# A change to a kernel

A Trainium2 kernel in Tile. Each change is traced through the code before it is run; then its result is given, and at the end why.

## The inputs

From the reference program:

~~~python
D_MODEL = 2048
BATCH = 1
SEQ = 256
DEPTH = 1
N_MIXERS = 2
GRID_W = 64
N_HEADS = 16
HEAD_DIM = D_MODEL // N_HEADS
WIN_H_MAX = 8
WIN_W = 16
CONV_WIDTH = 31
D_FF = 4 * D_MODEL
N_CONV_LAYERS = (DEPTH + N_MIXERS - 1) // N_MIXERS
N_NA_LAYERS = DEPTH // N_MIXERS
NORM_EPS = 1e-5
CHUNK = 64
HEAD_DIM_2 = 128
N_HEADS_SB = 8
N_HEADS_FOX = 8
W_SB = N_HEADS_SB * HEAD_DIM_2
W_FOX = N_HEADS_FOX * HEAD_DIM_2
MIX_WIDTH = W_SB + W_FOX
IN_COLS = 3 * W_SB + 3 * W_FOX + N_HEADS_FOX
D_FF_2 = 4 * D_MODEL
Q_BLOCK = 128
EPS = 1e-6
_drawn_inputs = setup_inputs
def setup_inputs(seed=0):
    out = dict(first_inputs(seed))
    for name, value in second_inputs(seed + 1).items():
        if name != "x":
            out[name + "_2"] = value
    return out
def setup_inputs(seed=0):
    import zlib
    import numpy as np
    out = dict(_drawn_inputs(seed))
    spreads = {}
    factors = {'norm_mix_g': 3.879,
     'norm_ffn_g': 2.925,
     'conv_b_pw1': 3.34,
     'conv_ln_g': 3.372,
     'conv_ln_b': 3.562,
     'conv_b_dw': 5.631,
     'conv_b_pw2': 5.415}
    for name, (base, spread) in spreads.items():
        noise = np.random.default_rng([zlib.crc32(name.encode()), seed]).standard_normal(out[name].shape)
        drawn = base * np.exp(spread * noise) if base else spread * noise
        out[name] = __import__('jax').numpy.asarray(drawn.astype(out[name].dtype))
    for name, factor in factors.items():
        out[name] = (out[name] * factor).astype(out[name].dtype)
    return out
~~~

## The kernel

This version passes the check below. Parts that the changes do not touch are left out, as marked.

~~~python
from contextlib import ExitStack
import concourse.bass as bass
import concourse.tile as tile
from concourse import mybir
from concourse._compat import with_exitstack
from concourse.masks import make_identity
F32 = mybir.dt.float32
F32R = mybir.dt.float32r
AF = mybir.ActivationFunctionType
ALU = mybir.AluOpType
AX = mybir.AxisListType
PSUM = bass.MemoryType.PSUM
P = 128
T = 256
D = 2048
FF = 8192
KT = 31
PAD = 15
NB = 16
HD = 128
# ... lines 21 to 27 stand in the diff
@with_exitstack
def kernel_body(
    ctx, tc, x, norm_mix_g, norm_ffn_g, final_norm_g, w_pw1, b_pw1, w_dw, b_dw,
    ln_g, ln_b, w_pw2, b_pw2, ffn_up, ffn_down, g_attn, w_in, b_f, g_out_sb,
    g_out_fox, w_out, g_mlp, w_up2, w_down2, g_final, out,
):
    nc = tc.nc
    x, out = x[0], out[0]
    norm_mix_g, norm_ffn_g, g_attn, g_mlp = (a[0] for a in (norm_mix_g, norm_ffn_g, g_attn, g_mlp))
    w_pw1, b_pw1, w_dw, b_dw, ln_g, ln_b, w_pw2, b_pw2 = (
        a[0] for a in (w_pw1, b_pw1, w_dw, b_dw, ln_g, ln_b, w_pw2, b_pw2))
    ffn_up, ffn_down, w_in, w_out, w_up2, w_down2 = (
        a[0] for a in (ffn_up, ffn_down, w_in, w_out, w_up2, w_down2))
    g_out_sb, g_out_fox = g_out_sb[0], g_out_fox[0]
    const = ctx.enter_context(tc.tile_pool(name="const", bufs=1))
    wpool = ctx.enter_context(tc.tile_pool(name="wpool", bufs=3))
    xpool = ctx.enter_context(tc.tile_pool(name="xpool", bufs=7))
    work = ctx.enter_context(tc.tile_pool(name="work", bufs=6))
    small = ctx.enter_context(tc.tile_pool(name="small", bufs=2))
    psum = ctx.enter_context(tc.tile_pool(name="psum", bufs=2, space=PSUM))
    def ps2(shape, name):
        return psum.tile(shape, F32, tag="ps2", name=name, bufs=2)
    def ps1(shape, name):
        return psum.tile(shape, F32, tag="ps1", name=name, bufs=4)
    def wk(shape, name):
        return work.tile(shape, F32, tag="wk", name=name)
    def xt_tile(name):
        return xpool.tile([P, 4, 2, T], F32R, tag="xt", name=name)
    state = {}
    ident = const.tile([P, P], F32, name="ident")
    ones = const.tile([P, P], F32, name="ones")
    ones_c = const.tile([P, P], F32, name="ones_c")
# ... lines 60 to 62 left out
    col = const.tile([P, 4], F32, name="col")
    vt = const.tile([P, 176], F32, name="vt")
    wd = const.tile([P, NB, 32], F32, name="wd")
    bf16c = const.tile([16, 1], F32, name="bf16c")
    gcomb = const.tile([P, NB], F32, name="gcomb")
    res = const.tile([P, 2, D], F32, name="res")
    one_c, eps1_c, eps2_c, zero_c = (col[:, i:i + 1] for i in range(4))
    G_MIX, G_FFN, G_ATTN, G_MLP, G_FIN, B_DW, LN_G, LN_B = (16 * i for i in range(8))
    B_PW1, G_SB, G_FOX = 128, 160, 168
    def vcol(base, i):
        return vt[:, base + i:base + i + 1]
    def bcast_rows(v, name):
        t = xpool.tile([P, D], F32, tag="xt", name=name)
        nc.scalar.dma_start(out=t, in_=bass.AP(tensor=v.tensor, offset=v.offset, ap=[[0, P], [1, D]]))
        return t
# ... lines 78 to 81 left out
    def load(i):
        srcs, lo = steps[i][0]
        raw = wpool.tile([P, D], F32, tag="raw", name=f"raw{i}")
# ... lines 85 to 89 left out
    def split(i):
        srcs, eng = steps[i][0]
        raw = raws.pop(i)
# ... lines 93 to 100 left out
    def defer(n, fn):
        pending.append([n, fn])
# ... lines 103 to 132 left out
    mm = nc.tensor.matmul
# ... lines 134 to 136 left out
    def transpose_chunk(src, h, c, gain, dst):
        pt = ps1([P, 4, P], f"pt{h}{c}")
        for k in range(4):
            nc.tensor.transpose(pt[:, k, :], src[:, k * P:(k + 1) * P], ident)
        xf = wk([P, 4, P], "xf")
        g = gain[:, 4 * c:4 * c + 4].unsqueeze(2).to_broadcast([P, 4, P])
        nc.vector.tensor_tensor(out=xf, in0=pt, in1=g, op=ALU.mult)
        split_act(xf, dst[:, :, 0, h * P:(h + 1) * P], dst[:, :, 1, h * P:(h + 1) * P])
    def newton(r, a, t):
        nc.vector.tensor_tensor(out=t, in0=r, in1=r, op=ALU.mult)
        nc.vector.tensor_tensor(out=t, in0=t, in1=a, op=ALU.mult)
        nc.vector.tensor_scalar(out=t, in0=t, scalar1=-0.5, scalar2=1.5, op0=ALU.mult, op1=ALU.add)
        nc.vector.tensor_tensor(out=r, in0=r, in1=t, op=ALU.mult)
    def rstd_of(ss, eps, name):
        a = small.tile([P, 2], F32, tag="rs_a", name="rs_a")
        t = small.tile([P, 2], F32, tag="rs_t", name="rs_t")
        r = small.tile([P, 2], F32, tag=name, name=name)
        nc.vector.tensor_reduce(out=a, in_=ss, axis=AX.X, op=ALU.add)
        nc.vector.tensor_scalar(out=a, in0=a, scalar1=1.0 / D, scalar2=eps, op0=ALU.mult, op1=ALU.add)
        nc.scalar.activation(out=t, in_=a, func=AF.Ln)
        nc.scalar.activation(out=r, in_=t, func=AF.Exp, scale=-0.5)
        newton(r, a, t)
        return r
    def sumsq(ss, h, c):
        junk = wk([P, 512], "junk")
        nc.scalar.activation(out=junk, in_=res[:, h, c * 512:(c + 1) * 512], func=AF.Square,
                             accum_out=ss[:, h, c:c + 1])
    def new_ss(name):
        return small.tile([P, 2, 4], F32, tag="ss", name=name, bufs=2)
    def ws_unit(ps, hi, lo, xt, kq, m0=0, nm=4):
        for m in range(nm):
            for k in range(4):
                wh, wl = hi[:, k, m * P:(m + 1) * P], lo[:, k, m * P:(m + 1) * P]
                o = ps[m]
                last = kq == 3 and k == 3
                if last:
                    mm(o[:, 0:T], wl, xt[:, k, 0, :], start=False, stop=False, skip_group_check=True)
                mm(o, wh, xt[:, k, :, :], start=(kq == 0 and k == 0), stop=last)
                if not last:
                    mm(o[:, 0:T], wl, xt[:, k, 0, :], start=False, stop=False, skip_group_check=True)
    def xs_unit(ps, hi, lo, xt, first, last):
        for h in range(2):
            tok = slice(h * P, (h + 1) * P)
            for k in range(4):
                xh, xl = xt[:, k, 0, tok], xt[:, k, 1, tok]
                mm(ps[h], xh, hi[:, k, :], start=(first and k == 0), stop=False)
                mm(ps[h], xh, lo[:, k, :], start=False, stop=False)
# ... lines 184 to 241 stand in the diff
        for b in (0, 2):
            nc.gpsimd.affine_select(out=fmask[:, b, :], in_=fmask[:, b, :], pattern=[[-1, P]],
                                    compare_op=ALU.is_ge, fill=NEG, base=0, channel_multiplier=1)
            nc.gpsimd.affine_select(out=smask[:, b, :], in_=smask[:, b, :], pattern=[[1, P]],
# ... lines 246 to 253 stand in the diff
    s_bc = p1.tile([P, T], F32, name="s_bc")
    delta = p1.tile([P, T], F32, name="delta")
    lnr = p1.tile([P, T], F32, name="lnr")
# ... lines 257 to 277 stand in the diff
    def stats(xs, last=False):
        sq = wk([P, T], "sq")
        nc.scalar.activation(out=sq, in_=xs, func=AF.Square)
        if not last:
            nc.gpsimd.tensor_tensor(out=acc1, in0=acc1, in1=xs, op=ALU.add)
            nc.gpsimd.tensor_tensor(out=acc2, in0=acc2, in1=sq, op=ALU.add)
# ... lines 284 to 338 stand in the diff
                                  (acc2, state.pop(("sq", 14)), state.pop(("sq", 15))))):
            for j, rr in enumerate(rows):
                mm(e[:, i, :], ones_c, rr, start=(j == 0), stop=(j == 2))
        nc.scalar.copy(delta, e[:, 0, :])
        a, t = wk([P, T], "ln_a"), wk([P, T], "ln_t")
        nc.vector.tensor_tensor(out=t, in0=delta, in1=delta, op=ALU.mult)
        nc.vector.scalar_tensor_tensor(out=a, in0=e[:, 1, :], scalar=EPS1, in1=t, op0=ALU.add, op1=ALU.subtract)
        nc.scalar.activation(out=t, in_=a, func=AF.Ln)
        nc.scalar.activation(out=lnr, in_=t, func=AF.Exp, scale=-0.5)
        newton(lnr, a, t)
        ys = [xt_tile(f"y{q}") for q in range(4)]
        for cb in range(NB):
            t = wk([P, T], "ln_x")
            nc.vector.tensor_tensor(out=t, in0=xs_t[:, cb, :], in1=delta, op=ALU.subtract)
            nc.vector.tensor_tensor(out=t, in0=t, in1=lnr, op=ALU.mult)
            y = wk([P, T], "ln_y")
            nc.scalar.activation(out=y, in_=t, func=AF.Silu, bias=vcol(LN_B, cb), scale=vcol(LN_G, cb))
            split_act(y, ys[cb // 4][:, cb % 4, 0, :], ys[cb // 4][:, cb % 4, 1, :])
        state["y"] = ys
    def stage1_group(gi):
        cbs = groups[gi]
        if len(cbs) == 2:
            for kq in range(4):
                c0 = cbs[0] * P
# ... lines 363 to 371 stand in the diff
                            wh, wl = hi[:, k, m * P:(m + 1) * P], lo[:, k, m * P:(m + 1) * P]
                            first = kq == 0 and k == 0
                            last = kq == 3 and k == 3
                            mm(ps[:, m, :], wh, xt[:, k, 0, :], start=first and m % 2 == 0, stop=False,
                               skip_group_check=True)
                            mm(ps[:, m, :], wh, xt[:, k, 1, :], start=False, stop=False, skip_group_check=True)
                            mm(ps[:, m, :], wl, xt[:, k, 0, :], start=False, stop=last, skip_group_check=True)
                    if kq == 3:
                        glu(gi, ps)
                        defer(2, lambda: conv(gi))
                step(unit, fn)
        else:
            for kq in range(2):
                c0 = cbs[0] * P
                unit = ([(8, 256, 0, w_pw1[kq * 1024:(kq + 1) * 1024, c0:c0 + P]),
                         (8, 256, P, w_pw1[kq * 1024:(kq + 1) * 1024, D + c0:D + c0 + P])], "p")
                def fn(hi, lo, kq=kq):
                    if kq == 0:
                        state["pw1"] = ps2([P, 4, T], f"pw1_{gi}")
                        state["dg", gi] = diags(gi)
                    ps = state["pw1"]
                    for m in range(2):
                        for k in range(8):
                            xt = state["xa"][(kq * 8 + k) // 4]
                            wh, wl = hi[:, k, m * P:(m + 1) * P], lo[:, k, m * P:(m + 1) * P]
                            o = ps[:, 2 * m, :]
                            mm(o, wh, xt[:, k % 4, 0, :], start=(kq == 0 and k == 0), stop=False)
                            mm(o, wh, xt[:, k % 4, 1, :], start=False, stop=False)
                            mm(o, wl, xt[:, k % 4, 0, :], start=False, stop=(kq == 1 and k == 7))
                    if kq == 1:
                        glu(gi, ps)
                        if gi == 7:
                            defer(1, lambda: conv(gi))
# ... lines 405 to 408 left out
    def post_chunk(c, ss, gain, xts, delay):
        for h in range(2):
            sumsq(ss, h, c)
        def tr():
            xt = xt_tile("xn")
# ... lines 414 to 419 left out
    def pw2():
        def evac(ps, c):
# ... lines 422 to 428 left out
            if c == 3:
                r = rstd_of(state["ss"], EPS1, "r1")
                r2 = small.tile([P, 2], F32, tag="rsq", name="rsq1")
# ... lines 432 to 435 left out
        for q, c in order:
            def fn(hi, lo, q=q, c=c):
# ... lines 438 to 443 left out
                ps = state["pp", c]
# ... lines 445 to 448 left out
    def ffn(w_u, w_d, tail):
        NG = FF // 512
        def up(g):
            for kq in range(4):
                def fn(hi, lo, kq=kq):
# ... lines 454 to 457 left out
                    if kq == 3:
                        act = xt_tile("act")
                        for i in range(2):
                            ps = pss[i]
# ... lines 462 to 469 left out
        def down(g):
            for c in range(4):
                def fn(hi, lo, c=c):
                    ps = [ps1([P, 512], f"dn{h}") for h in range(2)]
                    xs_unit(ps, hi, lo, state["act", g], True, True)
                    for h in range(2):
                        r = res[:, h, c * 512:(c + 1) * 512]
                        nc.vector.scalar_tensor_tensor(out=r, in0=ps[h], scalar=state["rsq"][:, h:h + 1], in1=r,
                                                       op0=ALU.mult, op1=ALU.add)
                    if g == NG - 1:
                        tail(c)
                    if c == 3:
                        state.pop(("act", g))
                step(unit_std(w_d, g * 512, c * 512), fn)
        up(0)
        for g in range(NG):
            if g + 1 < NG:
                up(g + 1)
            down(g)
    def ffn1_tail(c):
        if c == 0:
            state["ss"] = new_ss("ss2")
            state["xt"] = []
            nc.vector.tensor_tensor(out=gcomb, in0=vt[:, G_FIN:G_FIN + 16], in1=vt[:, G_ATTN:G_ATTN + 16], op=ALU.mult)
            state["row"] = bcast_rows(final_norm_g, "gfin1")
        post_chunk(c, state["ss"], gcomb, state["xt"], 1)
        if c == 3:
            state["r1"] = rstd_of(state["ss"], EPS1, "r1")
            state["after"] = second_norm
    def second_norm():
        r1, rowbc = state["r1"], state.pop("row")
        ss = new_ss("ss3")
        for c in range(4):
            for h in range(2):
                r = res[:, h, c * 512:(c + 1) * 512]
# ... lines 505 to 523 stand in the diff
        state["ap"] = ap
        wf = ap.tile([P, NB, 8], F32, name="wf")
        nc.scalar.dma_start(out=wf, in_=w_in[:, 6144:6152].rearrange("(k p) c -> p k c", p=P))
        state["wf"] = wf
    def forget_gate():
        ap, wf = state["ap"], state["wf"]
        pf = ps1([P, T], "pf")
        for kb in range(NB):
            rep = ap.tile([P, 16, 8], F32, tag="wfr", name="wfr", bufs=2)
            nc.vector.tensor_copy(rep, wf[:, kb, :].unsqueeze(1).to_broadcast([P, 16, 8]))
            wh = ap.tile([P, P], F32R, tag="wfh", name="wfh", bufs=2)
            wl = ap.tile([P, P], F32R, tag="wfl", name="wfl", bufs=2)
            split_act(rep.rearrange("p a b -> p (a b)"), wh, wl)
            xt = state["xt"][kb // 4]
            k = kb % 4
            mm(pf, wh, xt[:, k, 0, :], start=(kb == 0), stop=False)
            mm(pf, wh, xt[:, k, 1, :], start=False, stop=False)
            mm(pf, wl, xt[:, k, 0, :], start=False, stop=(kb == NB - 1))
        f = wk([16, T], "f_a")
        a = wk([16, T], "f_b")
        c16 = ap.tile([16, T], F32, name="c16")
        nc.vector.tensor_tensor(out=f, in0=pf[0:16, :], in1=state["rb"][0:16, 0, :], op=ALU.mult)
        nc.vector.tensor_scalar(out=f, in0=f, scalar1=bf16c, scalar2=None, op0=ALU.add)
        nc.scalar.activation(out=a, in_=f, func=AF.Abs)
        nc.scalar.activation(out=a, in_=a, func=AF.Exp, scale=-1.0)
        nc.scalar.activation(out=a, in_=a, func=AF.Ln, bias=one_c[0:16, :])
        nc.vector.scalar_tensor_tensor(out=f, in0=f, scalar=0.0, in1=a, op0=ALU.min, op1=ALU.subtract)
        nc.vector.memset(a, 1.0)
        nc.vector.tensor_tensor_scan(out=c16, data0=a, data1=f, initial=0.0, op0=ALU.mult, op1=ALU.add)
        state["c16"] = c16
# ... lines 554 to 560 stand in the diff
            def z_step(heads=heads, st=st):
                for h in heads:
                    z = ps1([P, 3, P], f"z{h}")
                    if kind == "fox":
                        hh = 4 * grp + h
                        lr = [wk([16, T], t) for t in ("lf", "rf")]
                        nc.vector.tensor_scalar(out=lr[0], in0=state["c16"], scalar1=ident[0:16, hh:hh + 1],
                                                scalar2=ident[0:16, 8 + hh:9 + hh], op0=ALU.mult, op1=ALU.subtract)
                        nc.vector.tensor_scalar(out=lr[1], in0=state["c16"], scalar1=ident[0:16, 8 + hh:9 + hh],
                                                scalar2=ident[0:16, hh:hh + 1], op0=ALU.mult, op1=ALU.add)
                        mm(z[:, 0, :], qT[:, h, 0:P], kT[:, h, 0:P], start=True, stop=False)
                        mm(z[:, 0, :], lr[0][:, 0:P], lr[1][:, 0:P], start=False, stop=True)
                        o = z[:, 1:3, :]
                        mm(o, qT[:, h, P:T], kT[:, h, :], start=True, stop=False)
                        mm(o, lr[0][:, P:T], lr[1], start=False, stop=True)
                        zm = ap.tile([P, 3, P], F32, tag="at", name="zm", bufs=6)
                        nc.vector.tensor_tensor(out=zm, in0=z, in1=fmask, op=ALU.add)
                        mx = small.tile([P, 2], F32, tag="mx", name="mx")
                        nc.vector.tensor_reduce(out=mx[:, 0:1], in_=zm[:, 0, :], axis=AX.X, op=ALU.max)
                        nc.vector.tensor_reduce(out=mx[:, 1:2], in_=zm[:, 1:3, :], axis=AX.XY, op=ALU.max)
                        nc.vector.tensor_scalar(out=mx, in0=mx, scalar1=-1.0, scalar2=None, op0=ALU.mult)
                        sm = small.tile([P, 2], F32, tag="sm", name="sm")
                        pe = ap.tile([P, 3, P], F32, tag="at", name="pe", bufs=6)
                        nc.scalar.activation(out=pe[:, 0, :], in_=zm[:, 0, :], func=AF.Exp, bias=mx[:, 0:1],
                                             accum_out=sm[:, 0:1])
                        nc.scalar.activation(out=pe[:, 1:3, :], in_=zm[:, 1:3, :], func=AF.Exp, bias=mx[:, 1:2],
                                             accum_out=sm[:, 1:2])
                        nc.vector.reciprocal(out=sm, in_=sm)
                        nc.vector.tensor_scalar(out=pe[:, 0, :], in0=pe[:, 0, :], scalar1=sm[:, 0:1], scalar2=None,
                                                op0=ALU.mult)
                        nc.vector.tensor_scalar(out=pe[:, 1:3, :], in0=pe[:, 1:3, :], scalar1=sm[:, 1:2], scalar2=None,
                                                op0=ALU.mult)
                        st["p", h] = pe
                    else:
                        mm(z[:, 0:2, :], kT[:, h, 0:P], qT[:, h, :], start=True, stop=True, skip_group_check=True)
                        mm(z[:, 2, :], kT[:, h, P:T], qT[:, h, P:T], start=False, stop=True, skip_group_check=True)
                        e = ap.tile([P, 3, P], F32, tag="at", name="e", bufs=6)
# ... lines 598 to 604 left out
            def mid_step(heads=heads, st=st):
                for h in heads:
# ... lines 607 to 611 left out
                        a = ap.tile([P, 3, P], F32, tag="at", name="pTs", bufs=6)
                        nc.scalar.copy(a, pt)
                    else:
                        z, e = st["z", h], st["e", h]
                        mm(z[:, 0:2, :], tri, e[:, 0:2, :], start=False, stop=True, skip_group_check=True)
                        mm(z[:, 2, :], tri, e[:, 2, :], start=False, stop=True, skip_group_check=True)
                        mm(z[:, 1, :], state["negones"], e[:, 2, :], start=False, stop=True, skip_group_check=True)
                        a = ap.tile([P, 3, P], F32, tag="at", name="a", bufs=6)
                        nc.scalar.activation(out=a, in_=z, func=AF.Exp)
                        nc.vector.tensor_tensor(out=a, in0=a, in1=smask, op=ALU.mult)
                    st["a", h] = a
            def av_step(heads=heads, st=st):
                o = ps1([P, 2, T], "o")
                for i, h in enumerate(heads):
# ... lines 626 to 630 left out
                    mm(o[:, i, :], v[:, 0, h * HD:(h + 1) * HD], b01, start=(i == 0), stop=True, skip_group_check=True)
                    mm(o[:, i, P:T], v[:, 1, h * HD:(h + 1) * HD], b2, start=False, stop=True, skip_group_check=True)
                sq = wk([P, 2, T], "osq")
                nc.scalar.activation(out=sq, in_=o, func=AF.Square)
                st["o"], st["sq"] = o, sq
            def norm_step(heads=heads, st=st):
                o, sq = st["o"], st["sq"]
                m = ps1([P, 2, T], "om")
                mm(m, state["ones_h"], sq, start=True, stop=True)
                l, r, t = wk([P, 2, T], "hl"), wk([P, 2, T], "hr"), wk([P, 2, T], "ht")
                nc.scalar.activation(out=l, in_=m, func=AF.Ln, bias=eps2_c)
                nc.scalar.activation(out=r, in_=l, func=AF.Exp, scale=-0.5)
                nc.vector.tensor_tensor(out=t, in0=r, in1=r, op=ALU.mult)
                nc.vector.scalar_tensor_tensor(out=t, in0=m, scalar=EPS2, in1=t, op0=ALU.add, op1=ALU.mult)
                nc.vector.tensor_scalar(out=t, in0=t, scalar1=-0.5, scalar2=1.5, op0=ALU.mult, op1=ALU.add)
                nc.vector.tensor_tensor(out=r, in0=r, in1=t, op=ALU.mult)
                for i, h in enumerate(heads):
                    g = vcol(G_FOX if kind == "fox" else G_SB, 4 * grp + h)
# ... lines 649 to 656 stand in the diff
            base = 0 if kind == "sb" else 3072
            for which in (0, 1):
                for kq in range(4):
                    def fn(hi, lo, kq=kq, which=which):
                        ap = state["ap"]
                        if kq == 0:
                            state["pj"] = [ps2([P, 2, 512], f"pj{i}") for i in range(2)]
                        pss = state["pj"]
                        ws_unit([pss[m // 2][:, m % 2, :] for m in range(4)], hi, lo, state["xt"][kq], kq)
                        if kq == 3:
                            dst = ap.tile([P, 4, T], F32, tag="qk", name=f"qk{which}", bufs=4)
                            rb = state["rb"][:, 1 - which:2 - which, :].to_broadcast([P, 2, T])
                            for i in range(2):
                                t = wk([P, 2, T], "q_t")
                                nc.scalar.copy(t, pss[i][:, :, T:2 * T])
                                nc.vector.tensor_tensor(out=t, in0=pss[i][:, :, 0:T], in1=t, op=ALU.add)
                                nc.vector.tensor_tensor(out=dst[:, 2 * i:2 * i + 2, :], in0=t, in1=rb, op=ALU.mult)
                            state["qk", gi, which] = dst
                            if gi == 0 and which == 0:
                                defer(1, forget_gate)
                    step(unit_std(w_in, kq * 512, base + 1024 * which + 512 * grp), fn)
            for kq in range(4):
# ... lines 679 to 685 stand in the diff
                        for h in range(2):
                            nc.scalar.activation(out=v[:, h, :], in_=state["pjv"][h], func=AF.Copy,
                                                 scale=state["rt"][:, h:h + 1])
                        mt = xt_tile("mt")
                        state["mt", gi] = mt
                        sts = attention(kind, grp, (state["qk", gi, 0], state["qk", gi, 1]), v, mt)
                        for n, s in zip((1, 2, 3, 4, 5, 6, 7, 8), sts):
                            defer(n, s)
                step(unit_std(w_in, kq * 512, base + 2048 + 512 * grp), fn)
        for gi, (kind, grp) in enumerate(GROUPS):
            proj(kind, grp, gi)
        rows = {0: 1024, 1: 1536, 2: 0, 3: 512}
        for c in range(4):
# ... lines 699 to 705 stand in the diff
                            r = res[:, h, c * 512:(c + 1) * 512]
                            nc.vector.tensor_tensor(out=r, in0=state["wo"][h], in1=r, op=ALU.add)
# ... lines 708 to 714 stand in the diff
                    nc.vector.tensor_tensor(out=r, in0=ps[h], in1=r, op=ALU.add)
                if c == 0:
                    state["ss"] = new_ss("ss4")
                    state["xt"] = []
                post_chunk(c, state["ss"], vt[:, G_MLP:G_MLP + 16], state["xt"], 1)
                if c == 3:
                    r = rstd_of(state["ss"], EPS2, "r1")
                    r2 = small.tile([P, 2], F32, tag="rsq", name="rsq2")
                    nc.vector.tensor_tensor(out=r2, in0=r, in1=r, op=ALU.mult)
                    state["rsq"] = r2
            step(unit_std(w_out, rows[3], c * 512), fn)
    def ffn2_tail(c):
        if c == 0:
            state["ss"] = new_ss("ss5")
            state["row"] = bcast_rows(g_final, "gfin2")
        rowbc = state["row"]
        for h in range(2):
            sumsq(state["ss"], h, c)
        for h in range(2):
            r = res[:, h, c * 512:(c + 1) * 512]
            nc.vector.tensor_tensor(out=r, in0=r, in1=rowbc[:, c * 512:(c + 1) * 512], op=ALU.mult)
        if c == 3:
            r = rstd_of(state["ss"], EPS2, "r1")
            for cc in range(2):
                for h in range(2):
                    v = res[:, h, cc * 1024:(cc + 1) * 1024]
                    if h == 0:
                        nc.scalar.activation(out=v, in_=v, func=AF.Copy, scale=r[:, h:h + 1])
                    else:
                        nc.vector.tensor_scalar(out=v, in0=v, scalar1=r[:, h:h + 1], scalar2=None, op0=ALU.mult)
                    eng = nc.sync if h == 0 else nc.scalar
                    eng.dma_start(out=out[h * P:(h + 1) * P, cc * 1024:(cc + 1) * 1024], in_=v)
    for gi in range(len(groups)):
# ... lines 748 to 750 left out
    mixer()
    ffn(w_up2, w_down2, ffn2_tail)
    first_ffn = steps[48][1]
    def opened(hi, lo):
        open_attention()
        ones_h = state["ap"].tile([P, P], F32, name="ones_h")
        nc.gpsimd.memset(ones_h, 1.0 / HD)
        negones = state["ap"].tile([P, P], F32, name="negones")
        nc.gpsimd.memset(negones, -1.0)
        state["ones_h"], state["negones"] = ones_h, negones
# ... lines 761 to 772 stand in the diff
        "conv_b_dw", "conv_ln_g", "conv_ln_b", "conv_w_pw2", "conv_b_pw2", "ffn_w_up", "ffn_w_down",
        "g_attn_2", "w_in_2", "b_f_2", "g_out_sb_2", "g_out_fox_2", "w_out_2", "g_mlp_2", "w_up_2",
        "w_down_2", "g_final_2"]
_OUTS = [((1, 256, 2048), "float32")]
def kernel(**inputs):
    import numpy as _np
    import concourse.bacc as _bacc
    import concourse.tile as _tile
    from concourse import mybir as _mybir
    from concourse.bass_utils import run_bass_kernel_spmd as _run
    nc = _bacc.Bacc("TRN2", target_bir_lowering=False, num_devices=1)
    arrays, args = {}, []
    for name in _INS:
        a = _np.ascontiguousarray(inputs[name])
        arrays[f"in_{name}_dram"] = a
        args.append(nc.dram_tensor(f"in_{name}_dram", a.shape, _mybir.dt.from_np(a.dtype), kind="ExternalInput").ap())
    for i, (shape, dtype) in enumerate(_OUTS):
        dt = _mybir.dt.from_np(_np.dtype(dtype))
        args.append(nc.dram_tensor(f"out_{i}_dram", shape, dt, kind="ExternalOutput").ap())
# ... lines 792 to 796 left out
~~~

## The check

Each version is built for the chip and then run in the instruction-level simulator with its race detector on. The run must end, and the outputs must be finite and agree with the reference within bounds. A version can fail by a data race, a semaphore race, a deadlock, NaN or inf, wrong values, a read of memory that it has not written, or a refusal by the build. The simulator fills memory that was never written with NaN and refuses most reads of bytes that still belong to an earlier tile. Tile gives a tile its slot at its first write; tiles of one tag take their slots in the order in which the code first writes them, while other ready work may be reordered; a deadlock over slots is found when the kernel is built. The race detector takes semaphore waits and drains, with what follows from them, as order. Queue order serves between TensorE's matmuls and transposes, except in the row-tile case below; on another engine it does not order a compute instruction's write after an earlier compute instruction's read, whatever the distance. It also counts as data races, when nothing orders them, two engines on one PSUM bank and 32-partition quadrant, reads included; two matmuls from different row tiles of one tiling mode into one bank and quadrant; and two Pool instructions in which different Q7 cores both read or both write the same 16 partitions, the cores being counted from each operand's start partition. A wait on an engine's compute instruction covers its earlier compute instructions. Most reads of SBUF or PSUM bytes last written under another tensor's name are refused, padding included.

## Change 1, to the kernel above

~~~diff
--- before.py
+++ after.py
@@ -21,7 +21,7 @@
 EPS1 = 1e-5
 EPS2 = 1e-6
 NEG = -3.0e38
-N_PE = 4
+N_PE = 3
 N_PE_LAST = (10, 15)
 LOADS = 3
 SPLITS = 2
@@ -184,58 +184,65 @@
                 mm(ps[h], xl, hi[:, k, :], start=False, stop=(last and k == 3))
     s1 = ExitStack()
     p1 = s1.enter_context(tc.tile_pool(name="stage1", bufs=1))
+    cpool = s1.enter_context(tc.tile_pool(name="cpool", bufs=4))
     def prologue():
+        nc.vector.memset(col[:, 0:1], 1.0)
+        nc.vector.memset(col[:, 1:2], EPS1)
+        nc.vector.memset(col[:, 2:3], EPS2)
+        nc.vector.memset(col[:, 3:4], 0.0)
+        warm = small.tile([P, 2], F32, tag="rs_t", name="warm")
+        nc.scalar.activation(out=warm[:, 0:1], in_=one_c, func=AF.Ln)
+        nc.scalar.activation(out=warm[:, 1:2], in_=zero_c, func=AF.Exp)
         for h in range(2):
             for j in range(2):
                 nc.sync.dma_start(out=res[:, h, j * 1024:(j + 1) * 1024],
                                   in_=x[h * P:(h + 1) * P, j * 1024:(j + 1) * 1024])
         make_identity(nc, ident)
-        nc.vector.memset(col[:, 0:1], 1.0)
-        nc.vector.memset(col[:, 1:2], EPS1)
-        nc.vector.memset(col[:, 2:3], EPS2)
-        nc.vector.memset(col[:, 3:4], 0.0)
-        nc.vector.memset(ones, 1.0)
         va = wk([P, P], "va")
         vb = wk([P, P], "vb")
         for i, g in enumerate((norm_mix_g, norm_ffn_g, g_attn, g_mlp, final_norm_g, b_dw, ln_g, ln_b)):
-            nc.scalar.dma_start(out=va[16 * i:16 * i + 16, :], in_=g.rearrange("(k p) -> k p", p=P))
-        nc.scalar.dma_start(out=vb[0:32, :], in_=b_pw1.rearrange("(k p) -> k p", p=P))
-        nc.scalar.dma_start(out=vb[32:40, :], in_=g_out_sb.rearrange("(k p) -> k p", p=P))
-        nc.scalar.dma_start(out=vb[40:48, :], in_=g_out_fox.rearrange("(k p) -> k p", p=P))
-        wdr = wpool.tile([P, D], F32, tag="raw", name="wdr")[0:KT, :]
-        nc.scalar.dma_start(out=wdr, in_=w_dw)
-        rowbc = bcast_rows(b_pw2, "bpw2")
-        for j in range(2):
-            nc.scalar.dma_start(out=bf16c[8 * j:8 * j + 8, :], in_=b_f.rearrange("o p -> p o"))
+            nc.gpsimd.dma_start(out=va[16 * i:16 * i + 16, :], in_=g.rearrange("(k p) -> k p", p=P))
+        nc.gpsimd.dma_start(out=vb[0:32, :], in_=b_pw1.rearrange("(k p) -> k p", p=P))
+        nc.gpsimd.dma_start(out=vb[32:40, :], in_=g_out_sb.rearrange("(k p) -> k p", p=P))
+        nc.gpsimd.dma_start(out=vb[40:48, :], in_=g_out_fox.rearrange("(k p) -> k p", p=P))
         ss0 = new_ss("ss0")
+        nc.vector.memset(ss0, 0.0)
         for h in range(2):
-            for c in range(4):
-                sumsq(ss0, h, c)
+            for j in range(2):
+                for c in range(2):
+                    sumsq(ss0, h, 2 * j + c)
         r = rstd_of(ss0, EPS1, "r0")
         pv = ps1([P, 512], "pv")
         nc.tensor.transpose(pv[:, 0:P], va, ident)
         nc.tensor.transpose(pv[:, P:176], vb[:48, :], ident[:48, :48])
-        nc.scalar.copy(vt, pv[:, :176])
-        xts = []
-        for c in range(4):
-            xt = xt_tile(f"xa{c}")
-            xts.append(xt)
-            for h in range(2):
-                xn = wk([P, 512], "xn")
-                src = res[:, h, c * 512:(c + 1) * 512]
-                if h == 0:
-                    nc.scalar.activation(out=xn, in_=src, func=AF.Copy, scale=r[:, h:h + 1])
-                else:
-                    nc.vector.tensor_scalar(out=xn, in0=src, scalar1=r[:, h:h + 1], scalar2=None, op0=ALU.mult)
-                transpose_chunk(xn, h, c, vt[:, G_MIX:G_MIX + 16], xt)
-        state["xa"] = xts
-        pw = ps1([P, NB, 32], "pw")
-        for cb in range(NB):
-            nc.tensor.transpose(pw[:, cb, 0:KT], wdr[:, cb * P:(cb + 1) * P], ident[:KT, :KT])
-        nc.vector.tensor_copy(wd[:, :, 0:KT], pw[:, :, 0:KT])
+        nc.vector.tensor_copy(vt, pv[:, :176])
+        state["r0"], state["xa"] = r, []
+        nc.vector.memset(ones, 1.0)
+    def first_chunk(c):
+        r = state["r0"]
+        xt = xt_tile(f"xa{c}")
         for h in range(2):
-            nc.gpsimd.tensor_tensor(out=res[:, h, :], in0=res[:, h, :], in1=rowbc, op=ALU.add)
-        nc.gpsimd.memset(ones_c, 1.0 / 1024)
+            xn = wk([P, 512], "xn")
+            src = res[:, h, c * 512:(c + 1) * 512]
+            if h == 0:
+                nc.scalar.activation(out=xn, in_=src, func=AF.Copy, scale=r[:, h:h + 1])
+            else:
+                nc.vector.tensor_scalar(out=xn, in0=src, scalar1=r[:, h:h + 1], scalar2=None, op0=ALU.mult)
+            transpose_chunk(xn, h, c, vt[:, G_MIX:G_MIX + 16], xt)
+        state["xa"].append(xt)
+    def load_conv_weights():
+        for q in range(4):
+            wdr = wk([KT, 512], "wdr")
+            nc.scalar.dma_start(out=wdr, in_=w_dw[:, q * 512:(q + 1) * 512])
+            pw = ps1([P, 4, 32], "pw")
+            for k in range(4):
+                nc.tensor.transpose(pw[:, k, 0:KT], wdr[:, k * P:(k + 1) * P], ident[:KT, :KT])
+            nc.vector.tensor_copy(wd[:, 4 * q:4 * q + 4, 0:KT], pw[:, :, 0:KT])
+    def late_constants():
+        rowbc = bcast_rows(b_pw2, "bpw2")
+        for j in range(2):
+            nc.scalar.dma_start(out=bf16c[8 * j:8 * j + 8, :], in_=b_f.rearrange("o p -> p o"))
+        nc.gpsimd.memset(ones_c, 1.0 / 768)
         nc.gpsimd.memset(fmask, 0.0)
         nc.gpsimd.memset(smask, 1.0)
         nc.gpsimd.memset(tri, -1.0)
@@ -246,8 +253,13 @@
                                     compare_op=ALU.is_ge, fill=0.0, base=-1, channel_multiplier=-1)
         nc.gpsimd.affine_select(out=tri, in_=tri, pattern=[[-1, P]], compare_op=ALU.is_ge,
                                 fill=0.0, base=0, channel_multiplier=1)
+        state["bpw2"] = rowbc
+    def add_bias_rows():
+        rowbc = state.pop("bpw2")
+        for h in range(2):
+            nc.gpsimd.tensor_tensor(out=res[:, h, :], in0=res[:, h, :], in1=rowbc, op=ALU.add)
     xs_t = p1.tile([P, NB, T], F32, name="xs_t")
-    u_t = [p1.tile([P, 2, T + 2 * PAD], F32, name=f"u{i}") for i in range(3)]
+    u_t = [p1.tile([P, 2, T + 2 * PAD], F32, name=f"u{i}") for i in range(2)]
     acc0 = p1.tile([P, T], F32, name="acc0")
     acc1 = p1.tile([P, T], F32, name="acc1")
     acc2 = p1.tile([P, T], F32, name="acc2")
@@ -257,21 +269,27 @@
     groups = [(2 * i, 2 * i + 1) for i in range(7)] + [(14,), (15,)]
     def glu(gi, ps):
         cbs = groups[gi]
-        u = u_t[gi % 3]
+        u = u_t[gi % 2]
+        state["u_p", gi] = []
         for i, cb in enumerate(cbs):
             sg = wk([P, T], "sg")
             nc.scalar.activation(out=sg, in_=ps[:, 2 + i, :], func=AF.Sigmoid, bias=vcol(B_PW1, 16 + cb))
-            nc.vector.scalar_tensor_tensor(out=u[:, i, PAD:PAD + T], in0=ps[:, i, :], scalar=vcol(B_PW1, cb),
+            up = ps1([P, 512], "u_p")
+            nc.vector.memset(up[:, 0:PAD], 0.0)
+            nc.vector.memset(up[:, T + PAD:T + 2 * PAD], 0.0)
+            nc.vector.scalar_tensor_tensor(out=up[:, PAD:PAD + T], in0=ps[:, i, :], scalar=vcol(B_PW1, cb),
                                            in1=sg, op0=ALU.add, op1=ALU.mult)
+            nc.scalar.copy(u[:, i, PAD:PAD + T], up[:, PAD:PAD + T])
+            state["u_p", gi].append(up)
     def diags(gi):
         cbs = groups[gi]
         n = N_PE if len(cbs) == 2 else N_PE_LAST[gi - 7]
         dg = []
         for i, cb in enumerate(cbs):
             for j in range(n):
-                if len(dg) % 8 == 0:
-                    t = p1.tile([P, 8, P], F32, tag="dg", name=f"dg{gi}", bufs=3)
-                d = t[:, len(dg) % 8, :]
+                if len(dg) % 4 == 0:
+                    t = p1.tile([P, 4, P], F32, tag="dg", name=f"dg{gi}", bufs=6)
+                d = t[:, len(dg) % 4, :]
                 nc.scalar.activation(out=d, in_=ident, func=AF.Copy, scale=wd[:, cb, j:j + 1])
                 dg.append(d)
         return dg
@@ -284,55 +302,57 @@
         return sq
     def conv(gi):
         cbs = groups[gi]
-        u = u_t[gi % 3]
+        u = u_t[gi % 2]
         dg = state.pop(("dg", gi))
         ca = ps1([P, 2, T], f"ca{gi}")
-        if len(cbs) == 2:
-            n = N_PE
-            for i in range(2):
-                for j in range(n):
-                    mm(ca[:, i, :], dg[i * n + j], u[:, i, j:j + T], start=(j == 0), stop=(j == n - 1))
-            for j in range(n, KT):
-                for i, cb in enumerate(cbs):
-                    nc.vector.scalar_tensor_tensor(out=ca[:, i, :], in0=u[:, i, j:j + T],
-                                                   scalar=wd[:, cb, j:j + 1], in1=ca[:, i, :],
+        n = len(dg) // len(cbs)
+        for i in range(len(cbs)):
+            for j in range(n):
+                mm(ca[:, i, :], dg[i * n + j], u[:, i, j:j + T], start=(j == 0), stop=(j == n - 1))
+        u_p = state.pop(("u_p", gi))
+        ways = 1 if len(cbs) == 2 else 2
+        acc = {}
+        for j in range(n, KT):
+            for i, cb in enumerate(cbs):
+                src, w, k = u_p[i][:, j:j + T], wd[:, cb, j:j + 1], (i, (j - n) % ways)
+                if k in acc:
+                    nc.vector.scalar_tensor_tensor(out=acc[k], in0=src, scalar=w, in1=acc[k],
                                                    op0=ALU.mult, op1=ALU.add)
-            for i, cb in enumerate(cbs):
-                v = xs_t[:, cb, :]
-                if cb < 8:
-                    nc.scalar.activation(out=v, in_=ca[:, i, :], func=AF.Identity, bias=vcol(B_DW, cb))
-                    nc.gpsimd.tensor_tensor(out=acc0, in0=acc0, in1=v, op=ALU.add)
+                    continue
+                acc[k] = cpool.tile([P, T], F32, tag="acc", name="acc")
+                if cb < 8 or k[1] == 1:
+                    nc.vector.tensor_scalar(out=acc[k], in0=src, scalar1=w, scalar2=None, op0=ALU.mult)
                 else:
-                    nc.vector.scalar_tensor_tensor(out=v, in0=ca[:, i, :], scalar=vcol(B_DW, cb), in1=s_bc,
-                                                   op0=ALU.add, op1=ALU.subtract)
-                    stats(v)
-            if gi == 3:
-                sp = ps1([P, T], "sp")
-                mm(sp, ones_c, acc0, start=True, stop=True)
-                nc.scalar.copy(s_bc, sp)
-                nc.gpsimd.memset(ones_c, 1.0 / D)
-                for cb in range(8):
-                    nc.gpsimd.tensor_tensor(out=xs_t[:, cb, :], in0=xs_t[:, cb, :], in1=s_bc, op=ALU.subtract)
-                    stats(xs_t[:, cb, :])
+                    nc.vector.scalar_tensor_tensor(out=acc[k], in0=src, scalar=w, in1=s_bc,
+                                                   op0=ALU.mult, op1=ALU.subtract)
+        for i, cb in enumerate(cbs):
+            if ways == 2:
+                nc.vector.tensor_tensor(out=acc[i, 0], in0=acc[i, 0], in1=acc[i, 1], op=ALU.add)
+            nc.vector.scalar_tensor_tensor(out=xs_t[:, cb, :], in0=ca[:, i, :], scalar=vcol(B_DW, cb),
+                                           in1=acc[i, 0], op0=ALU.add, op1=ALU.add)
+        if gi < 6:
+            defer(4, lambda: conv_out(gi))
+        elif gi == 6:
+            defer(1, lambda: conv_out(gi))
         else:
-            cb = cbs[0]
-            n = N_PE_LAST[gi - 7]
-            for j in range(n):
-                mm(ca[:, 0, :], dg[j], u[:, 0, j:j + T], start=(j == 0), stop=(j == n - 1))
-            a = [wk([P, T], f"cv{i}") for i in range(2)]
-            for j in range(n, KT):
-                i = (j - n) % 2
-                w = wd[:, cb, j:j + 1]
-                src = u[:, 0, j:j + T]
-                if j == n:
-                    nc.vector.tensor_scalar(out=a[0], in0=src, scalar1=w, scalar2=vcol(B_DW, cb),
-                                            op0=ALU.mult, op1=ALU.add)
-                else:
-                    nc.vector.scalar_tensor_tensor(out=a[i], in0=src, scalar=w, in1=s_bc if j == n + 1 else a[i],
-                                                   op0=ALU.mult, op1=ALU.subtract if j == n + 1 else ALU.add)
-            nc.vector.tensor_tensor(out=a[0], in0=a[0], in1=a[1], op=ALU.add)
-            nc.vector.tensor_tensor(out=xs_t[:, cb, :], in0=ca[:, 0, :], in1=a[0], op=ALU.add)
-            state["sq", cb] = stats(xs_t[:, cb, :], last=True)
+            state["sq", cbs[0]] = stats(xs_t[:, cbs[0], :], last=True)
+    def conv_out(gi):
+        cbs = groups[gi]
+        if gi <= 2:
+            for cb in cbs:
+                nc.gpsimd.tensor_tensor(out=acc0, in0=acc0, in1=xs_t[:, cb, :], op=ALU.add)
+        if gi == 2:
+            sp = ps1([P, T], "sp")
+            mm(sp, ones_c, acc0, start=True, stop=True)
+            nc.scalar.copy(s_bc, sp)
+            nc.gpsimd.memset(ones_c, 1.0 / D)
+            cbs = range(6)
+        if gi == 2 or gi == 3:
+            for cb in cbs:
+                nc.gpsimd.tensor_tensor(out=xs_t[:, cb, :], in0=xs_t[:, cb, :], in1=s_bc, op=ALU.subtract)
+        if gi >= 2:
+            for cb in cbs:
+                stats(xs_t[:, cb, :])
     def layer_norm():
         e = ps1([P, 2, T], "lne")
         for i, rows in enumerate(((acc1, xs_t[:, 14, :], xs_t[:, 15, :]),
@@ -363,9 +383,18 @@
                 unit = ([(4, 512, 0, w_pw1[kq * 512:(kq + 1) * 512, c0:c0 + 256]),
                          (4, 512, 256, w_pw1[kq * 512:(kq + 1) * 512, D + c0:D + c0 + 256])], "p")
                 def fn(hi, lo, kq=kq):
+                    if gi == 0:
+                        first_chunk(kq)
                     if kq == 0:
                         state["pw1"] = ps2([P, 4, T], f"pw1_{gi}")
+                    if gi == 0 and kq == 3:
+                        load_conv_weights()
+                    if kq == (3 if gi == 0 else 0):
                         state["dg", gi] = diags(gi)
+                    if gi == 1 and kq == 0:
+                        late_constants()
+                    if gi == 2 and kq == 0:
+                        add_bias_rows()
                     ps, xt = state["pw1"], state["xa"][kq]
                     for m in range(4):
                         for k in range(4):
@@ -505,19 +534,23 @@
                 nc.vector.scalar_tensor_tensor(out=r, in0=r, scalar=r1[:, h:h + 1], in1=rowbc[:, c * 512:(c + 1) * 512],
                                                op0=ALU.mult, op1=ALU.mult)
                 sumsq(ss, h, c)
-        r2 = rstd_of(ss, EPS2, "r2")
-        rt = small.tile([P, 2], F32, tag="rt", name="rt")
-        nc.vector.tensor_tensor(out=rt, in0=r1, in1=r2, op=ALU.mult)
-        state["rt"] = rt
-        pr = ps1([P, T], "pr")
-        for h in range(2):
-            dgr = wk([P, P], "dgr")
-            nc.vector.tensor_scalar(out=dgr, in0=ident, scalar1=rt[:, h:h + 1], scalar2=None, op0=ALU.mult)
-            mm(pr[:, h * P:(h + 1) * P], ones, dgr, start=True, stop=True)
-        rb = state["ap"].tile([P, 2, T], F32, name="rb")
-        nc.scalar.copy(rb[:, 0, :], pr)
-        nc.scalar.activation(out=rb[:, 1, :], in_=pr, func=AF.Copy, scale=float(HD) ** -0.5)
-        state["rb"] = rb
+        def rate():
+            r2 = rstd_of(ss, EPS2, "r2")
+            rt = small.tile([P, 2], F32, tag="rt", name="rt")
+            nc.vector.tensor_tensor(out=rt, in0=r1, in1=r2, op=ALU.mult)
+            state["rt"] = rt
+            def spread():
+                pr = ps1([P, T], "pr")
+                for h in range(2):
+                    dgr = wk([P, P], "dgr")
+                    nc.vector.tensor_scalar(out=dgr, in0=ident, scalar1=rt[:, h:h + 1], scalar2=None, op0=ALU.mult)
+                    mm(pr[:, h * P:(h + 1) * P], ones, dgr, start=True, stop=True)
+                rb = state["ap"].tile([P, 2, T], F32, name="rb")
+                nc.scalar.copy(rb[:, 0, :], pr)
+                nc.scalar.activation(out=rb[:, 1, :], in_=pr, func=AF.Copy, scale=float(HD) ** -0.5)
+                state["rb"] = rb
+            defer(1, spread)
+        defer(1, rate)
     s2 = ExitStack()
     def open_attention():
         ap = s2.enter_context(tc.tile_pool(name="attn", bufs=1))
@@ -554,7 +587,7 @@
     def attention(kind, grp, qk, v, mt):
         ap = state["ap"]
         qT, kT = qk
-        out_steps = []
+        per_pair = []
         for pair in range(2):
             st = {}
             heads = (2 * pair, 2 * pair + 1)
@@ -649,8 +682,8 @@
                     nc.vector.scalar_tensor_tensor(out=l[:, i, :], in0=o[:, i, :], scalar=g, in1=r[:, i, :],
                                                    op0=ALU.mult, op1=ALU.mult)
                 split_act(l, mt[:, heads[0]:heads[0] + 2, 0, :], mt[:, heads[0]:heads[0] + 2, 1, :])
-            out_steps += [z_step, mid_step, av_step, norm_step]
-        return out_steps
+            per_pair.append((z_step, mid_step, av_step, norm_step))
+        return [s for both in zip(*per_pair) for s in both]
     GROUPS = (("fox", 0), ("fox", 1), ("sb", 0), ("sb", 1))
     def mixer():
         def proj(kind, grp, gi):
@@ -679,7 +712,8 @@
                 def fn(hi, lo, kq=kq):
                     ap = state["ap"]
                     if kq == 0:
-                        state["pjv"] = [ps1([P, 512], f"pv{h}") for h in range(2)]
+                        pv = ps2([P, 2, 512], "pv")
+                        state["pjv"] = [pv[:, h, :] for h in range(2)]
                     xs_unit(state["pjv"], hi, lo, state["xt"][kq], kq == 0, kq == 3)
                     if kq == 3:
                         v = ap.tile([P, 2, 512], F32, tag="v", name="v", bufs=2)
@@ -699,7 +733,8 @@
             for gi in range(3):
                 def fn(hi, lo, gi=gi, c=c):
                     if gi == 0:
-                        state["wo"] = [ps1([P, 512], f"wo{h}") for h in range(2)]
+                        wo = ps2([P, 2, 512], "wo")
+                        state["wo"] = [wo[:, h, :] for h in range(2)]
                     xs_unit(state["wo"], hi, lo, state["mt", gi], gi == 0, gi == 2)
                     if gi == 2:
                         for h in range(2):
@@ -708,7 +743,8 @@
                 step(unit_std(w_out, rows[gi], c * 512), fn)
         for c in range(4):
             def fn(hi, lo, c=c):
-                ps = [ps1([P, 512], f"wo{h}") for h in range(2)]
+                wo = ps2([P, 2, 512], "wo")
+                ps = [wo[:, h, :] for h in range(2)]
                 xs_unit(ps, hi, lo, state["mt", 3], True, True)
                 for h in range(2):
                     r = res[:, h, c * 512:(c + 1) * 512]
@@ -761,12 +797,12 @@
         first_ffn(hi, lo)
     steps[48] = (steps[48][0], opened)
     with tc.manual_schedule():
+        prologue()
         nc.gpsimd.memset(acc0, 0.0)
         nc.gpsimd.memset(acc1, 0.0)
         nc.gpsimd.memset(acc2, 0.0)
         for u in u_t:
             nc.gpsimd.memset(u, 0.0)
-        prologue()
         emit_all()
     s2.close()
 _INS = ["x", "norm_mix_g", "norm_ffn_g", "final_norm_g", "conv_w_pw1", "conv_b_pw1", "conv_w_dw",
~~~

### Trace

**Step 1. The hunks, in order.**
- `N_PE = 3`, was 4: taps per block on TensorE in two-block groups.
- `cpool` (SBUF, tag `acc`, bufs 4) opens on `s1`. The prologue moves `col`, adds `warm`, moves vector loads to the Pool queue and zeroes `ss0`. It splits into `first_chunk`, `load_conv_weights`, `late_constants` and `add_bias_rows`. `ones_c` becomes 1/768.
- `u_t` goes from 3 tiles to 2. `glu` builds `u_p` in PSUM (`ps1`) and copies it to `u`. `dg` goes from 3 tiles of 8 to 6 tiles of 4.
- `conv` accumulates in `cpool` tiles. `conv_out` is new and deferred.
- `second_norm` defers `rate`, which defers `spread`.
- Attention steps of two pairs are interleaved. `pv` and `wo` move from `ps1` to `ps2`.
- Memsets of `acc*` and `u` come after `prologue()`.

**Step 2. Prologue.** `warm` reads `one_c` and `zero_c`, which the four `col` memsets write first; Ln(1)=0 and Exp(0)=1 are finite. `va` gets 8 DMAs of 16 rows, so 128 rows. `vb` gets rows 0:32, 32:40 and 40:48, and only `vb[:48, :]` is transposed. The DMAs are fp32 to fp32 on the Pool queue, with no PSUM side. `sumsq` covers c = 0,1 then 2,3 for each h, so all 8 columns of `ss0` are filled. `vt` is written before `first_chunk(0)` reads its gain columns. Does the split leave `xa` short? `first_chunk(kq)` appends entry kq before `state["xa"][kq]` is indexed, for kq 0 to 3. Group 1 finds all four.

**Step 3. Conv weights.** At gi=0, kq=3, `load_conv_weights()` runs before `diags(0)`. q=0 fills `wd` blocks 0..3 and q=3 fills 12..15, taps 0..30. `wdr` is [31,512] at 2048 B, exactly the `wk` size. The transposes use `ident[:31,:31]` and write fp32. No tap of `wd` is read before that point.

**Step 4. `u_p` contents.** Columns 0:15 and 271:286 are zeroed and 15:271 come from the GLU. Conv reads `j:j+256`, whose last end at j=30 is 286. So all bytes read are written under that name. The write is fp32 to PSUM by VectorE, with one PSUM input (`ps`) and `sg` in SBUF. The conv operations have `u_p` in PSUM with `acc` or `s_bc` in SBUF; the final one has `ca` in PSUM and `acc` in SBUF. One PSUM tensor each satisfies the Trainium skill's PSUM page, which says a second one reads as zeros. `u` has zero margins from the Pool memset, traced before every copy.

**Step 5. Could ScalarE's copy of `u_p` collide with VectorE's tap reads in that bank?** Both touch one tile, and Tile serialises a same-bank pair of two engines within a tensor. `ca` is another bank. This closes.

**Step 6. `ps1` has 4 slots.** For a middle group, two `u_p` live from kq=3 of gi to `conv(gi)`, one step later. `ca` makes 3. At gi=4, kq=0, `conv_out(2)` needs `sp` while `u_p` of group 3 is live: 2+1, then `ca`, at most 4. At gi=7: two `u_p` of group 6, `ca6` and one `u_p` of group 7 make at most 4. At gi=8 the demand is lower. In gi=0 the `pt` and `pw` tiles are each drained before the GLU.

**Step 7. `u_t` with two tiles.** `glu(2)` writes `u_t[0]` at gi=2, kq=3; `conv(0)` was traced at gi=1, kq=0. `glu(8)` writes `u_t[0]` after `conv(6)`. This closes on Tile's write-after-read dependency.

**Step 8. `dg`.** Two-block groups make 6 diagonals, so 2 tiles; group 7 makes 10, so 3 tiles; group 8 makes 15, so 4 tiles. At gi=7: 2+3=5 of 6. At gi=8, kq=0, would 3+4=7 exceed 6? The body of `defer`'s runner is left out. In the passing version the demand was 2+2=4 against 3 slots at this same point, with the same `defer(1, ...)`. It built, so `conv(7)` must release before `diags(8)` needs its last slot. With that release, 4 of 6 are used. The disagreement is resolved by that count. `n = len(dg) // len(cbs)` gives 3, 10 and 15.

**Step 9. Conv arithmetic.** With two blocks, ways=1: j=3 starts `acc[(i,0)]`, and j=4..30 accumulate. With ways=2, n=10: j=10 starts chain 0 with `- s_bc` (cb=14), j=11 starts chain 1 without it, and the two are summed once. With n=15, j=15 and j=16 do the same. `ca` second-region `start=True` clears bits but not the finished first half's data. `acc` needs 2 tiles per conv of 4.

**Step 10. The shift.** Is 1/768 the right count? `acc0` takes gi 0..2, blocks 0..5: 6·128 = 768. `s_bc` is written in `conv_out(2)` at gi=4, kq=0. Its first reader in conv is `conv(4)` (cb=8) at gi=5, kq=0. Blocks 0..5 are shifted in `conv_out(2)`, 6 and 7 in `conv_out(3)`, and 8..15 in conv. Each is shifted once. Stats: range(6), then 6,7, then 8..13, with 14 and 15 through `layer_norm`. `conv_out(6)`, one step after `conv(6)`, precedes `conv(8)`. `ones_c` gets 1/768 at gi=1, kq=0, before its matmul, and 1/D afterwards.

**Step 11. SBUF total, bytes per partition.** const is 24,384: `res` 16384, `wd` 2048, `vt` 704, three squares 1536, masks and `tri` 3584 (shapes inferred from use), small items 128. `raw` is 24576; the high and low tiles, if 3 each, 49152. `xpool` 57344, `work` 12288, `small` about 640. Stage 1: `xs_t` 16384, `u` 2·2304, six [P,T] 6144, `dg` 12288, `cpool` 4096, together 43520. The sum is 211904 against about 212,800, so it fits by about 900. The `wpool` part sits in left-out lines; the net growth of about 1.8 KiB is certain.

**Step 12. `rate` and `spread`.** `rb` is read at kq=3 of the first projection and in `forget_gate`. If `second_norm` runs around the mixer's kq=0, `rate` follows at kq=1 and `spread` at kq=2, one step early enough. The caller of `state["after"]` is left out, so one step of slack cannot be confirmed. `ss3` and `r1` stay live with bufs 2, and no third of either is asked for.

**Step 13. Attention interleave.** Order is z0, z1, mid0, mid1, av0, av1, norm0, norm1. For `sb`, `z` stays open from z to mid: 4 heads, 4 `ps1` banks. Does anything else want `ps1` between? The projections use `ps2`, and `pv` and `wo` now do as well. `mid_step` for `sb` writes back into `z`. So 4 of 4 holds. Then `o`, `o`, `om` make 3. For `at`, fox peaks at three `pe`, `zm` and the new `pe`: 5 of 6. For `sb` four `e` plus `a` is 5. `wk`: two `osq` with `l`, `r`, `t` make 5 of 6. All 8 steps end within the 12 that follow.

**Step 14. `ps2`.** `pv` takes 2 banks once a `pj` tile is evacuated at the earlier kq=3. The next `pj` pair waits for the ScalarE scale of `pv`, traced earlier. Each `[:, h, :]` is one full bank with its own `start`.

**Step 15. Forecast.** No fault followed from the printed lines. The riskiest new access is the four open `sb` `z` banks, closed by `pv = ps2([P, 2, 512], "pv")` and `wo = ps2([P, 2, 512], "wo")`. Remaining risk is the SBUF margin and the left-out defer timing. The version is expected to pass.

Verdict before the run: it passes the check (chance of passing: 82 in 100).

### Result

The version passed the check.

## Why change 1 passed

A near version deadlocked:

~~~text
DeadlockException: Deadlock detected!
Tile z2_11126 (needed by I-11127, InstMatmult from kernel.py::628) is waiting for a slot of tag 'ps1' of pool 'psum' (bufs=4); all of that tag's slots are held by wo0_11100, wo1_11101, z0_11076, z1_11085.
Tile raw230_11186 (needed by I-11187, InstDMACopy from kernel.py::88) is waiting for a slot of tag 'raw' of pool 'wpool' (bufs=3); all of that tag's slots are held by raw227_11042, raw228_11094, raw229_11144.
If the tiles on a line above must be live at the same time, raise bufs= for their tag or give some of them another tag.
  line 825, in kernel: with _tile.TileContext(nc) as tc:
~~~

From that version to this one:

~~~diff
--- before.py
+++ after.py
@@ -713,5 +713,6 @@
                     ap = state["ap"]
                     if kq == 0:
-                        state["pjv"] = [ps1([P, 512], f"pv{h}") for h in range(2)]
+                        pv = ps2([P, 2, 512], "pv")
+                        state["pjv"] = [pv[:, h, :] for h in range(2)]
                     xs_unit(state["pjv"], hi, lo, state["xt"][kq], kq == 0, kq == 3)
                     if kq == 3:
@@ -733,5 +734,6 @@
                 def fn(hi, lo, gi=gi, c=c):
                     if gi == 0:
-                        state["wo"] = [ps1([P, 512], f"wo{h}") for h in range(2)]
+                        wo = ps2([P, 2, 512], "wo")
+                        state["wo"] = [wo[:, h, :] for h in range(2)]
                     xs_unit(state["wo"], hi, lo, state["mt", gi], gi == 0, gi == 2)
                     if gi == 2:
@@ -742,5 +744,6 @@
         for c in range(4):
             def fn(hi, lo, c=c):
-                ps = [ps1([P, 512], f"wo{h}") for h in range(2)]
+                wo = ps2([P, 2, 512], "wo")
+                ps = [wo[:, h, :] for h in range(2)]
                 xs_unit(ps, hi, lo, state["mt", 3], True, True)
                 for h in range(2):
~~~

The deciding place is the `sb` attention after the last projection. `zip(*per_pair)` now yields z, z, mid, mid, so heads 0 to 3 all have an open `z`. `mid_step` still adds into each with `start=False`, which keeps it live: 4 of the 4 `ps1` slots.

For the last group all of these steps but the first run under the first `w_out` loop. That loop opens its sums at `gi == 0` and drains them at `gi == 2`, so they span three steps. `wo = ps2([P, 2, 512], "wo")` puts them in the other tag, one 4096-byte tile of two banks.

The near version took them from `ps1`. Its message lists the holders `wo0`, `wo1`, `z0`, `z1`, and `z2` waits: 2 + 4 = 6 against 4. `wo` cannot drain before its `gi == 2` step, and `z0`, `z1` cannot before `mid_step`, which is traced after `z2`. The `raw230` wait is likely a consequence of the same stall.

The rule comes from the check and the message: tiles of a tag take slots in the order of their first writes, and the cycle is found at build. By count, `pv` opens only at the ninth step after an attention is deferred, when every `z` is closed. The second `w_out` loop opens and drains within one step. Neither is shown to matter (not run separately).

On a chip. No chip run of this version is shown, and a pass in the simulator leaves that open.

The trace in hindsight. The forecast was right. Step 13 decided it: "4 heads, 4 `ps1` banks", with `wo` moved to `ps2`. The near version's message confirms that count for the first `w_out` loop.

Step 15 also credits `pv`, but the message holds no `pv` tile.

Step 8 (7 tiles against 6) leaned on the left-out runner of `defer`, step 11 on high and low tiles "if 3 each", and step 12 on the unseen caller of `state["after"]`. The pass settles that `dg` slots suffice, that the SBUF total fits and that `rb` is ready in time. It does not settle the exact margin.

To carry over. When deferred steps of two head pairs are interleaved, count the PSUM tiles of each tag that stay open at once, and add any accumulator of the surrounding loop that spans several of those steps.
